# A change to a kernel

A Trainium2 kernel in Tile. Each change is traced through the code before it is run; then its result is given, and at the end why.

## The inputs

From the reference program:

~~~python
D_MODEL = 1024
BATCH = 1
SEQ = 512
DEPTH = 2
N_EVEN = (DEPTH + 1) // 2
N_ODD = DEPTH // 2
D_A = D_MODEL // 2
D_B = D_MODEL // 2
CONV_A = 31
CONV_B = 3
D_IN_EVEN = 2 * D_A + 3 * D_B
D_RNN = D_MODEL
RNN_BLOCK = 256
RNN_HEADS = D_RNN // RNN_BLOCK
CONV_C = 4
LRU_C = 8.0
N_EXPERTS = 16
N_EXPERT_GROUPS = 4
EXPERTS_PER_GROUP = N_EXPERTS // N_EXPERT_GROUPS
TOP_K = 2
D_EXPERT = D_MODEL
MOE_BLOCK = 128
LN_EPS = 1e-5
ALPHA = (2.0 * DEPTH) ** 0.25
BETA = (8.0 * DEPTH) ** -0.25
kernel_name = "hybrid_conformer_shortconv_rglru_grouped_moe_deepnorm"
_drawn_inputs = setup_inputs
def setup_inputs(seed: int = 0) -> dict:
    key = jax.random.key(seed)
    ks = jax.random.split(key, 26)
    nrm = lambda k, shape, s: jax.random.normal(k, shape, jnp.float32) * s
    a0 = jax.random.uniform(ks[19], (N_ODD, D_RNN), jnp.float32, 0.9, 0.999)
    s0 = a0 ** (1.0 / LRU_C)
    lam = jnp.log(s0) - jnp.log1p(-s0)
    return {
        "x": nrm(ks[0], (BATCH, SEQ, D_MODEL), 1.0),
        "ln1_g": 1.0 + nrm(ks[1], (DEPTH, D_MODEL), 0.02),
        "ln1_b": nrm(ks[2], (DEPTH, D_MODEL), 0.02),
        "ln2_g": 1.0 + nrm(ks[3], (DEPTH, D_MODEL), 0.02),
        "ln2_b": nrm(ks[4], (DEPTH, D_MODEL), 0.02),
        "even_w_in": nrm(ks[5], (N_EVEN, D_MODEL, D_IN_EVEN), D_MODEL ** -0.5),
        "even_a_dw": nrm(ks[6], (N_EVEN, CONV_A, D_A), CONV_A ** -0.5),
        "even_a_dw_b": nrm(ks[7], (N_EVEN, D_A), 0.02),
        "even_a_ln_g": 1.0 + nrm(ks[8], (N_EVEN, D_A), 0.02),
        "even_a_ln_b": nrm(ks[9], (N_EVEN, D_A), 0.02),
        "even_b_dw": nrm(ks[10], (N_EVEN, CONV_B, D_B), CONV_B ** -0.5),
        "even_w_out": nrm(ks[11], (N_EVEN, D_A + D_B, D_MODEL), BETA * (D_A + D_B) ** -0.5),
        "odd_w_in": nrm(ks[12], (N_ODD, D_MODEL, 2 * D_RNN), D_MODEL ** -0.5),
        "odd_c_dw": nrm(ks[13], (N_ODD, CONV_C, D_RNN), CONV_C ** -0.5),
        "odd_c_dw_b": nrm(ks[14], (N_ODD, D_RNN), 0.02),
        "odd_w_gate_a": nrm(ks[15], (N_ODD, RNN_HEADS, RNN_BLOCK, RNN_BLOCK), RNN_BLOCK ** -0.5),
        "odd_b_gate_a": nrm(ks[16], (N_ODD, RNN_HEADS, RNN_BLOCK), 0.02),
        "odd_w_gate_x": nrm(ks[17], (N_ODD, RNN_HEADS, RNN_BLOCK, RNN_BLOCK), RNN_BLOCK ** -0.5),
        "odd_b_gate_x": nrm(ks[18], (N_ODD, RNN_HEADS, RNN_BLOCK), 0.02),
        "odd_lam": lam,
        "odd_w_out": nrm(ks[20], (N_ODD, D_RNN, D_MODEL), BETA * D_RNN ** -0.5),
        "w_router": nrm(ks[21], (D_MODEL, N_EXPERTS), D_MODEL ** -0.5),
        "b_router": nrm(ks[22], (N_EXPERTS,), 0.01),
        "moe_w1": nrm(ks[23], (DEPTH, N_EXPERTS, D_MODEL, D_EXPERT), D_MODEL ** -0.5),
        "moe_w3": nrm(ks[24], (DEPTH, N_EXPERTS, D_MODEL, D_EXPERT), D_MODEL ** -0.5),
        "moe_w2": nrm(ks[25], (DEPTH, N_EXPERTS, D_EXPERT, D_MODEL), BETA * D_EXPERT ** -0.5),
    }
def setup_inputs(seed=0):
    import zlib
    import numpy as np
    out = dict(_drawn_inputs(seed))
    spreads = {}
    factors = {'even_a_ln_g': 3.03, 'even_a_ln_b': 4.335, 'odd_b_gate_a': 32.962, 'odd_b_gate_x': 8.0}
    for name, (base, spread) in spreads.items():
        noise = np.random.default_rng([zlib.crc32(name.encode()), seed]).standard_normal(out[name].shape)
        drawn = base * np.exp(spread * noise) if base else spread * noise
        out[name] = __import__('jax').numpy.asarray(drawn.astype(out[name].dtype))
    for name, factor in factors.items():
        out[name] = (out[name] * factor).astype(out[name].dtype)
    return out
~~~

## The kernel

This version passes the check below. Parts that the changes do not touch are left out, as marked.

~~~python
import math
from collections import deque
from contextlib import ExitStack
import concourse.bass as bass
import concourse.tile as tile
from concourse import mybir
from concourse.bass import ds
from concourse.masks import make_identity
from concourse._compat import with_exitstack
F32 = mybir.dt.float32
F32R = mybir.dt.float32r
BF = mybir.dt.bfloat16
I32 = mybir.dt.int32
AF = mybir.ActivationFunctionType
OP = mybir.AluOpType
AX = mybir.AxisListType
P = 128
T = 512
NT = T // P
D = 1024
KD = D // P
HALF = 512
E = 16
NG = 4
EPG = E // NG
# ... lines 26 to 122 stand in the diff
        self.dbg = dbg or {}
        self.cp = ctx.enter_context(tc.tile_pool(name="consts", bufs=1))
        self.vp = ctx.enter_context(tc.tile_pool(name="vp", bufs=NV))
        self.rp = ctx.enter_context(tc.tile_pool(name="rows", bufs=1))
        self.wp = ctx.enter_context(tc.tile_pool(name="wp", bufs=NW))
        self.sp = ctx.enter_context(tc.tile_pool(name="small", bufs=3))
# ... lines 129 to 134 stand in the diff
        return f"{s}{self.n}"
    def take(self, pool, shape, dt, s, tag):
        if self.kept is None:
            return pool.tile(list(shape), dt, name=self.nm(s), tag=tag)
        key = (tag, s, tuple(shape))
# ... lines 140 to 153 stand in the diff
    def S(self, shape, dt=F32, s="s", bufs=3):
        return self.sp.tile(shape, dt, name=self.nm(s), tag=s, bufs=bufs)
    def hilo(self, hi, lo, src, act=True):
        if act:
            self.nc.scalar.activation(hi, src, AF.Copy)
        else:
            self.nc.vector.tensor_copy(hi, src)
        self.nc.vector.tensor_tensor(lo, src, hi.bitcast(F32), op=OP.subtract)
    def identity(self):
        eye = self.W([P, P], F32, "eye")
# ... lines 164 to 166 left out
        self.ident = self.identr.bitcast(F32)
        t = self.C([P, 1])
        self.nc.scalar.activation(t, eye[:, 0:1], AF.Sigmoid)
    def consts(self):
# ... lines 171 to 174 left out
        nc.gpsimd.affine_select(out=self.tri, in_=self.ones, pattern=[[1, P]], compare_op=OP.is_gt,
                                fill=0.0, base=0, channel_multiplier=-1)
# ... lines 177 to 219 left out
        ps = self.bank([P, 2, E])
        nc.tensor.matmul(ps, one, s, start=True, stop=True)
        v.tensor_copy(self.lb, ps)
        yield
    def param_rows(self, rows, width, q):
        src = self.V([P, 1024], F32, "prow")
        self.nc.vector.memset(src[:, 0:width], 0.0)
        o = 0
        for r in rows:
            q.dma_start(src[o:o + r.shape[0], 0:width], r)
            o += r.shape[0]
        return src, width, o
# ... lines 232 to 238 stand in the diff
    def bcast_rows(self, vec, s, q=None):
        t = self.R("in" if s[0] == "g" else "out", s)
        (q or self.nc.scalar).dma_start(t, bass.AP(tensor=vec.tensor, offset=vec.offset, ap=[[0, P], [1, D]]))
        return t
    def stats(self, parts):
        st = self.S([P, 2, 6], F32, "bst", bufs=4)
        for h, q in enumerate(parts):
            self.nc.vector.bn_stats(st[:, h], q)
        return self.moments(st[:, 0:len(parts)])
    def moments(self, st):
        nc = self.nc
        mv = self.S([P, 5], F32, "mv", bufs=4)
        nc.vector.bn_aggr(mv[:, 0:2], st)
# ... lines 252 to 254 left out
    def halves(self, z, n=HALF):
        return [z[:, h * n:(h + 1) * n] for h in range(2)]
# ... lines 257 to 263 stand in the diff
                                             x[:, (2 * b + j) * P:(2 * b + j + 1) * P], self.ident)
            res.append(ps)
        return res
    def scaled(self, ps, b, gb, on_act):
        nc = self.nc
        v = self.W([P, 2, 2 * P], F32, "xv")
# ... lines 270 to 276 left out
    def split_half(self, xT, src, b, half):
# ... lines 278 to 280 left out
        hi, lo = xT[b]
# ... lines 282 to 292 left out
    def project_in(self, xT, w):
        wh, wl = w
        ps = self.bank()
# ... lines 296 to 301 left out
        ws = []
        halves[0](lambda: ws.append(get()))
        ps = [self.bank(), self.bank()]
# ... lines 305 to 315 left out
        for _ in range(min(n, len(self.wo_left))):
            self.wo[self.wo_left.pop(0)] = self.ws.get()
    def out_part(self, t, ks, mix, first, last, hs=(0, 1)):
# ... lines 319 to 325 left out
        steps = [(i, k, h) for i, k in enumerate(ks) for h in hs]
        if last and t == NT - 1:
            steps.sort(key=lambda s: s[2])
        for i, k, h in steps:
            mh, ml = mix(k, t)
            wh, wl = self.wo[k]
# ... lines 332 to 335 left out
    def out_all(self, seq, ks, mix, g, b, ops):
        ws = self.ws
        B, A = ks[:4], ks[4:]
        for w in seq.split():
# ... lines 340 to 346 left out
            elif o == "X":
                self.out_part(3, A[:n], mix, False, False)
            elif o == "Y":
                self.out_part(3, A[n:], mix, False, True)
            elif o == "f":
# ... lines 352 to 354 left out
            elif o == "r":
                self.router_tile(n, g, b)
            elif o == "w":
# ... lines 358 to 365 stand in the diff
            elif o == "L":
                ws.lead = n
                ws.later = []
# ... lines 369 to 371 left out
    def rows_begin(self, src):
        self.xsrc, self.xrows, self.z = src, {}, {}
# ... lines 374 to 381 left out
    def out_sum(self, t, h):
# ... lines 383 to 385 left out
        z, st = self.z[t]
# ... lines 387 to 393 left out
    def out_done(self, t):
        z, st = self.z[t]
        self.z[t] = z, self.moments(st)
        del self.xrows[t], self.po[t]
    def plan_even(self):
# ... lines 399 to 404 left out
        for idx, c in enumerate(self.order0):
            self.ws.plan_cols(self.I["even_w_in"][0], c)
            if 15 <= idx < 19:
                self.ws.plan_rows(self.I["even_w_out"][0], ks.pop(0))
        for k in ks:
            self.ws.plan_rows(self.I["even_w_out"][0], k)
    def korder(self, layer):
        return list(range(KD)) if layer else [4, 5, 6, 7, 0, 1, 2, 3]
    def conv_mixer(self, xT, first, prm, hook):
        nc, ws = self.nc, self.ws
        W_A, B_A, W_B = 0, 31, 34
        self.out_begin(self.korder(0))
# ... lines 417 to 423 stand in the diff
            for s in list(range(2, 31)) + [1]:
                if s == 1:
                    o = self.conv[i] = self.W([P, T], F32, "cacc")
                    nc.vector.tensor_copy(o[:, 0:1], acc[:, 0:1])
                nc.vector.scalar_tensor_tensor(o[:, s:], av[:, 0:T - s], prm[:, i, 30 - s:31 - s],
                                               acc[:, s:], op0=OP.mult, op1=OP.add)
                yield
        def conv_g(i, av):
            acc = self.W([P, T], F32, "cacc")
            nc.scalar.activation(acc, av, AF.Identity, bias=prm[:, i, B_A:B_A + 1],
# ... lines 434 to 497 left out
    def even_out(self, prm, g, b, meanwhile):
# ... lines 499 to 508 left out
        def back(t):
            ps = self.bank([P, 4, P])
            for i in range(4):
                nc.tensor.transpose(ps[:, i], nt[t][:, i * P:(i + 1) * P], self.ident)
            sl = self.W([P, 4, P], F32, "sl")
            for i in range(4):
                nc.scalar.activation(sl[:, i], ps[:, i], AF.Silu,
                                     bias=prm[:, i, BE_A:BE_A + 1], scale=prm[:, i, G_A:G_A + 1])
            am[t] = self.V([P, 2, 4, P], F32R, "mixa")
            self.hilo(am[t][:, 0], am[t][:, 1], sl)
        def mix(k, t):
# ... lines 520 to 526 stand in the diff
        self.order1 = ("x0 a0 x1 i0 x2 g0 x3 y0 x4 g1 a1 x5 y1 i1 x6 g2 y2 x7 y3 g3 o y4 o y5 o y6 o y7").split()
        w_in = I["odd_w_in"][0]
        ks = self.korder(1)
        for s in self.order1:
            n = int(s[1:] or 0)
            if s[0] == "x":
                ws.plan_cols(w_in, KD + n)
            elif s[0] == "y":
                ws.plan_cols(w_in, n)
            elif s[0] in "ai":
                w = I["odd_w_gate_a" if s[0] == "a" else "odd_w_gate_x"][0]
# ... lines 538 to 562 left out
    def rglru_mixer(self, xT, first, wa, prm, hook):
        nc, ws, v, lsc = self.nc, self.ws, self.nc.vector, self.lsc
        W_C, B_C, B_GA, B_GX = 0, 4, 5, 6
        hs, self.mixo = {}, {}
        xc, xch = {}, {}
        wg = {0: [wa]}
        ys, work = {}, deque()
# ... lines 570 to 604 left out
        def gates(h):
            tp, t1 = [], []
            for i in range(2):
                j = 2 * h + i
                got = []
                for w, bias in ((wg[h // 2][0], B_GA), (wg[h // 2][1], B_GX)):
                    wh, wl = w
                    c0, k0 = i * P, 2 * (h % 2)
# ... lines 613 to 628 left out
        for pos, item in enumerate(self.order1):
# ... lines 630 to 650 left out
            elif kind in "ai":
                if item != "a0":
                    wg.setdefault(n, []).append(ws.get())
            elif kind == "g":
                gates(n)
                if n % 2:
                    wg.pop(n // 2)
                spend(3.0)
            else:
                self.out_weights(1)
# ... lines 661 to 667 stand in the diff
            self.router_turn(t, h)
# ... lines 669 to 671 left out
        store = self.router_tile(t, g, b, True)
# ... lines 673 to 690 stand in the diff
        self.rows = []
        for layer in range(2):
            pair = [self.tc.dram_tile([T + P, D], F32, name=self.nm(s)) for s in ("x1d", "acc")]
            for d in pair:
                self.nc.scalar.dma_start(d[T:T + P], src)
            self.rows.append(pair)
    def router_turn(self, t, h):
        nc = self.nc
        if h == 0:
            self.zT = self.V([P, KD, P], F32, "zT")
        z, ps = self.z[t][0], self.bank()
# ... lines 702 to 708 left out
    def router_tile(self, t, g, b, last=False):
# ... lines 710 to 721 left out
        parts = list(zip(self.halves(x1), self.halves(g), self.halves(b)))
# ... lines 723 to 738 left out
    def route(self, meanwhile):
# ... lines 740 to 748 left out
        lg = self.logit.rearrange("p t (g e) -> p (t g) e", g=NG)
# ... lines 750 to 782 left out
        v.tensor_tensor(tg(ge), tg(ge), gm[:, :, 1:2].broadcast_to([P, NT, NG]), op=OP.is_equal)
# ... lines 784 to 790 stand in the diff
        for t in range(NT):
            nc.tensor.matmul(ps[:, 1, 0], self.ones, ab[:, t], start=(t == 0), stop=(t == NT - 1))
        self.pos = self.S([P, NT, E], F32, "pos", bufs=1)
        v.scalar_tensor_tensor(self.pos, ps[:, 0], 1.0, ab, op0=OP.add, op1=OP.mult)
# ... lines 795 to 826 left out
    def slots(self, cols, between=None):
        return self.slot_rows(cols, [self.one_hot(pos) for pos, _ in cols], between)
    def one_hot(self, pos, eng=None):
        S = self.W([P, NT, P], BF, "S")
        for t in range(NT):
            (eng or self.nc.vector).tensor_scalar(S[:, t], self.iota, pos[:, t:t + 1], None, op0=OP.is_equal)
        return S
# ... lines 834 to 840 stand in the diff
        res = [(ii[:, i:i + 1], sg[:, i:i + 1]) for i in range(n)]
        mid = 6 if between is None else 3
        for i, ((_, aux), S) in enumerate(zip(cols, hot)):
# ... lines 844 to 846 left out
        v.tensor_tensor(u[:, 0:n], u[:, 0:n], ps[:, :, 0], op=OP.add)
# ... lines 848 to 854 stand in the diff
        return res
    def gather(self, slot):
        xe = self.R("in", "xe")
        self.nc.gpsimd.indirect_dma_start(
# ... lines 859 to 926 stand in the diff
        for h in range(2):
            nc.scalar.activation(y[:, h * HALF:(h + 1) * HALF], ys[h], AF.Identity, scale=slot[1])
        nc.gpsimd.indirect_dma_start(
# ... lines 930 to 995 stand in the diff
                    nc.vector.memset(it, 0.0)
                    self.kept = {}
# ... lines 998 to 1005 stand in the diff
        nc.gpsimd.iota(it, pattern=[[1, T]], base=0, channel_multiplier=0, allow_small_or_imprecise_dtypes=True)
        self.place = self.W([P, T], F32R, "place")
        tf = self.S([P, 1], F32, "tok", bufs=1)
        nc.vector.tensor_copy(tf, tok)
        nc.vector.tensor_scalar(self.place, it, tf, None, op0=OP.is_equal)
    def base_begin(self):
        nc = self.nc
        self.bz, self.bs, self.bp, self.yhl, self.bst = [], {}, {}, {}, {}
        for t in range(NT):
            z = self.V([P, D], F32, "az")
            self.nc.gpsimd.dma_start(z, self.acc[t * P:(t + 1) * P])
            self.bz.append(z)
    def base_split(self, t):
        z = self.bz[t]
        h, l = self.V([P, D], F32R, "azh"), self.V([P, D], F32R, "azl")
        self.nc.scalar.activation(h, z, AF.Copy)
        self.nc.gpsimd.tensor_tensor(l, z, h.bitcast(F32), op=OP.subtract)
        self.bs[t] = (h, l)
        self.bz[t] = None
    def base_mm(self, t, h):
        ps = self.bp[t, h] = self.bank()
        for i, q in enumerate(self.bs[t]):
            self.nc.tensor.matmul(ps, self.identr, q[:, h * HALF:(h + 1) * HALF], start=(i == 0), stop=False)
    def share(self, h, ps, gate):
        hi, lo = self.W([P, HALF], F32R, "yh"), self.W([P, HALF], F32R, "yl")
        self.nc.scalar.activation(hi, ps, AF.Copy, scale=gate)
        self.nc.vector.scalar_tensor_tensor(lo, ps, gate, hi.bitcast(F32), op0=OP.mult, op1=OP.subtract)
        self.yhl[h] = (hi, lo)
    def total_half(self, t, h):
        ps = self.bp[t, h]
        for i, q in enumerate(self.yhl[h]):
            self.nc.tensor.matmul(ps, self.place[:, t * P:(t + 1) * P], q, start=False, stop=(i == 1))
        if h == 0:
            self.bst[t] = self.S([P, 2, 6], F32, "bst", bufs=4)
        self.nc.vector.bn_stats(self.bst[t][:, h], ps)
# ... lines 1041 to 1043 left out
    def extra(self, layer, it):
        nc, v, I = self.nc, self.nc.vector, self.I
# ... lines 1046 to 1056 left out
        er = nc.gpsimd.value_load(ei[0:1, 0:1], min_val=0, max_val=E - 1)
        v.tensor_scalar(g[:, 3:4], g[:, 0:1], -1.0, float(E), op0=OP.mult, op1=OP.add)
        v.tensor_scalar(f[:, 1], self.desc, g[:, 3:4], None, op0=OP.is_equal)
        t = self.W([P, NT, E], F32, "xp")
        v.tensor_tensor(t, self.pos, f[:, 1:2].broadcast_to([P, NT, E]), op=OP.mult)
        pos = self.S([P, NT], F32, "xpos", bufs=1)
        v.tensor_reduce(pos, t, axis=AX.X, op=OP.add)
        v.tensor_scalar(pos, pos, g[:, 2:3], None, op0=OP.add)
        ax = self.W([P, NT, 6, E], F32, "xax")
# ... lines 1066 to 1068 left out
        v.tensor_reduce(af, ax, axis=AX.X, op=OP.add)
        a6 = self.S([P, NT, 6], BF, "xa6", bufs=1)
# ... lines 1071 to 1082 stand in the diff
            self.nc.vector.tensor_copy(t[:, i], self.aux[:, i].rearrange("p e c -> p c e"))
        return t.rearrange("p t c e -> p (t c) e")
@with_exitstack
def build(ctx, tc, I, out, dbg=None, stop=None):
    k = Trunk(ctx, tc, I, out, dbg)
    nc = tc.nc
    ctx.enter_context(tc.manual_schedule())
    ws = k.ws
    k.identity()
    xt = []
    def load(ts):
        for t in ts:
            x = k.V([P, D], F32, "x")
            nc.sync.dma_start(x, I["x"][0][t * P:(t + 1) * P])
            xt.append(x)
# ... lines 1098 to 1106 stand in the diff
    load((2, 3))
    ws.pump(4)
    rows0 = k.param_rows([I["even_a_dw"][0], I["even_a_dw_b"], I["even_a_ln_g"], I["even_a_ln_b"],
                          I["even_b_dw"][0]], 512, nc.gpsimd)
    rows1 = k.param_rows([I["odd_c_dw"][0], I["odd_c_dw_b"], I["odd_b_gate_a"].rearrange("o h n -> o (h n)"),
                          I["odd_b_gate_x"].rearrange("o h n -> o (h n)"), I["odd_lam"],
                          I["ln2_g"][0:1], I["ln2_b"][0:1], I["ln1_g"], I["ln1_b"]], 1024, nc.gpsimd)
    xT = {}
    def half(h, weights=None):
        for b, ps in enumerate(k.turn_half(xt[2 * h:2 * h + 2])):
# ... lines 1117 to 1121 left out
    ws.cap = 4
    first, xT = k.project_first(xT, ws.get, (lambda w: half(0, w), lambda: half(1)))
    ws.lead = 2
    ws.ahead()
    prm, prm1 = k.C([P, 4, 37]), k.C([P, KD, 14])
    steps = []
    def hook(idx):
        if idx == 1:
            k.channel_params(*rows0, prm)
        if idx == 2:
            ws.low(nc.gpsimd)
            ws.cap = 18
        if idx == 3:
            k.consts()
            k.dram_rows(rows1[0])
        if idx == 5:
            k.channel_params(*rows1, prm1)
            steps.append(k.router_weights(prm1[:, :, 10:11], prm1[:, :, 12:13]))
            next(steps[0])
        if idx in (8, 10):
            next(steps[0])
            ws.lead = 3
        if idx == 12:
# ... lines 1145 to 1151 stand in the diff
    xT = None
# ... lines 1153 to 1159 stand in the diff
    g1 = b1 = None
    k.moe(0, lambda: None)
    x2d = tc.dram_tile([T, D], F32, name="x2d")
    xT, ns, mvs = {}, [], []
    gb = prm1[:, :, 8:10]
    def normalise(t):
        pss, mv = mvs[t]
        nc.vector.scalar_tensor_tensor(mv[:, 4:5], mv[:, 0:1], -1.0, mv[:, 3:4], op0=OP.mult, op1=OP.mult)
        n = k.V([P, D], F32, "n2")
        for q, ps in zip(k.halves(n), pss):
# ... lines 1170 to 1178 left out
    ws.lead = 1
    turned = [k.turn_half(ns[2 * h:2 * h + 2]) for h in range(2)]
    wa = []
    def get():
        w = ws.get()
        if not wa:
            wa.append(ws.get())
        return w
    def half(h, weights=None):
# ... lines 1188 to 1195 left out
    def second():
        half(1)
        ws.low(nc.vector)
        ws.lead = 2
        ws.ahead()
    first, xT = k.project_first(xT, get, (lambda w: half(0, w), second))
    ws.lead = 2
    g2 = k.bcast_rows(I["ln2_g"][0], "g2")
    b2 = k.bcast_rows(I["ln2_b"][0], "b2")
    for t in range(NT):
        nc.gpsimd.tensor_tensor(ns[t], ns[t], g2, op=OP.mult)
# ... lines 1207 to 1213 stand in the diff
        if item == "x3":
            ws.lead = 3
            steps.append(k.router_weights(prm1[:, :, 11:12], prm1[:, :, 13:14]))
            next(steps[0])
        if item in ("x6", "x7"):
            next(steps[0])
        if item == "y0":
# ... lines 1221 to 1226 stand in the diff
    k.rglru_mixer(xT, first, wa[0], prm1, hook)
    xT = None
    ws.low(nc.vector)
    ws.lead = 0
    k.rows_begin(x2d)
    k.odd_out(late[0], late[1])
    late.clear()
    gb = []
    def last_loads():
        gb.append(k.bcast_rows(I["ln2_g"][1], "g2", nc.sync))
# ... lines 1237 to 1240 left out
    for t in range(NT + 2):
        if t < NT:
            todo.append(k.total(t))
        if 0 < t <= NT:
            pss, mv = todo[t - 1]
# ... lines 1246 to 1259 left out
_OUT = ((1, 512, 1024), 'float32')
def kernel(**inputs):
# ... lines 1262 to 1272 left out
    shape, dtype = _OUT
# ... lines 1274 to 1278 left out
~~~

## The check

Each version is built for the chip and then run in the instruction-level simulator with its race detector on. The run must end, and the outputs must be finite and agree with the reference within bounds. A version can fail by a data race, a semaphore race, a deadlock, NaN or inf, wrong values, a read of memory that it has not written, or a refusal by the build. The simulator fills memory that was never written with NaN and refuses most reads of bytes that still belong to an earlier tile. Tile gives a tile its slot at its first write; tiles of one tag take their slots in the order in which the code first writes them, while other ready work may be reordered; a deadlock over slots is found when the kernel is built. The race detector takes semaphore waits and drains, with what follows from them, as order. Queue order serves between TensorE's matmuls and transposes, except in the row-tile case below; on another engine it does not order a compute instruction's write after an earlier compute instruction's read, whatever the distance. It also counts as data races, when nothing orders them, two engines on one PSUM bank and 32-partition quadrant, reads included; two matmuls from different row tiles of one tiling mode into one bank and quadrant; and two Pool instructions in which different Q7 cores both read or both write the same 16 partitions, the cores being counted from each operand's start partition. A wait on an engine's compute instruction covers its earlier compute instructions. Most reads of SBUF or PSUM bytes last written under another tensor's name are refused, padding included.

## Change 1, to the kernel above

~~~diff
--- before.py
+++ after.py
@@ -26,97 +26,147 @@
 EPS = 1e-5
 ALPHA = 4.0 ** 0.25
 LRU_C = 8.0
-NV = 42
+NV = 21
 NW = 12
 def pt(ap, p=P):
     return ap.rearrange("(k p) n -> p k n", p=p)
 class Stream:
-    def __init__(self, k, cap, q):
+    def __init__(self, k, cap, q, raws=1 << 30, his=1 << 30):
         self.k, self.cap, self.q = k, cap, q
         self.queue, self.live, self.ready = deque(), deque(), deque()
         self.lead = self.loads = self.splits = self.held = 0
-        self.lates = deque()
+        self.raws, self.his = raws, his
         self.later = None
         self.low(k.nc.vector)
-    def tile(self, n, dt, s):
-        return self.k.V([P, D], dt, s).rearrange("p (n c) -> p n c", n=n)
-    def plan(self, n, src, late=False):
-        self.queue.append((n, src, late))
+    def tile(self, big, n, dt, s):
+        t = self.k.V8([P, 2 * D], dt, s) if big else self.k.V([P, D], dt, s)
+        return t.rearrange("p (n c) -> p n c", n=n)
+    def plan(self, n, src, big=False):
+        self.queue.append((n, src, big))
     def plan_cols(self, w, c):
         self.plan(KD, pt(w)[:, :, c * P:(c + 1) * P])
     def plan_rows(self, w, k):
         self.plan(1, pt(w)[:, k:k + 1])
-    def plan_expert(self, w1, w3, w2, halves=False, late=()):
-        u = 0
-        for h in range(2):
-            for k in range(0, KD, 2):
-                for w in (w1, w3):
-                    self.plan(2, pt(w)[:, k:k + 2, h * HALF:(h + 1) * HALF], u in late)
-                    u += 1
-        if halves:
-            for h in range(2):
-                for k in range(0, KD, 2):
-                    self.plan(2, pt(w2)[:, k:k + 2, h * HALF:(h + 1) * HALF])
-        else:
-            for k in range(KD):
-                self.plan_rows(w2, k)
+    def plan_up(self, w, j):
+        self.plan(2, w[2 * j * P:2 * (j + 1) * P].rearrange("(p i) n -> p i n", i=2), True)
+    def plan_half(self, w, j, c):
+        self.plan(4, w[4 * j * P:4 * (j + 1) * P].rearrange("(p i) n -> p i n", i=4)[:, :, c * HALF:(c + 1) * HALF], True)
+    def plan_experts(self, ws, halves=True):
+        self.plan_up(ws[0][0], 0)
+        for e, (w1, w3, w2) in enumerate(ws):
+            for j in range(1, 4):
+                self.plan_up(w1, j)
+            for j in range(4):
+                self.plan_up(w3, j)
+            if e + 1 < len(ws):
+                self.plan_up(ws[e + 1][0], 0)
+            for j in range(4):
+                if halves and e + 1 == len(ws):
+                    self.plan_half(w2, j % 2, j // 2)
+                else:
+                    self.plan_up(w2, j)
     def pump(self, cap=None):
-        while self.queue and self.held < (self.cap if cap is None else cap):
-            n, src, late = self.queue.popleft()
-            if late:
-                self.live.append((n, None, []))
-                self.lates.append((src, self.live[-1][2]))
-                continue
-            raw = self.tile(n, F32, f"raw{self.loads % 6}")
+        cap = self.cap if cap is None else cap
+        while self.queue and self.held + 1 + self.queue[0][2] <= cap:
+            n, src, big = self.queue.popleft()
+            raw = self.tile(big, n, F32, f"raw{self.loads % self.raws}" if self.raws < 99 else "raw")
             self.loads += 1
             self.q.dma_start(raw, src)
-            self.live.append((n, raw, [raw]))
-            self.held += 1
-    def late(self, n):
-        for _ in range(min(n, len(self.lates))):
-            src, parts = self.lates.popleft()
-            for i in range(2):
-                parts.append(self.k.W([P, HALF], F32, "rawh"))
-                self.q.dma_start(parts[i], src[:, i])
+            self.live.append((n, raw, big))
+            self.held += 1 + big
     def split(self):
         if not self.live:
-            self.pump(1)
-        n, raw, parts = self.live.popleft()
-        wh = self.tile(n, F32R, f"wh{self.splits % 3}")
-        wl = self.tile(n, F32R, f"wl{self.splits % 3}")
+            self.pump(2)
+        n, raw, big = self.live.popleft()
+        i = self.splits % self.his if self.his < 99 else ""
+        wh, wl = self.tile(big, n, F32R, f"wh{i}"), self.tile(big, n, F32R, f"wl{i}")
         self.splits += 1
-        if raw is None:
-            his = [wh[:, i] for i in range(2)]
-            los = [wl[:, i] for i in range(2)]
+        self.held -= 1 + big
+        self.k.nc.scalar.activation(wh, raw, AF.Copy)
+        if self.later is None:
+            self.lower(wl, raw, wh)
+        elif big:
+            self.later += [(wl[:, i], raw[:, i], wh[:, i]) for i in range(n)]
         else:
-            self.held -= 1
-            his, los = [wh], [wl]
-        for lo, p, hi in zip(los, parts, his):
-            self.k.nc.scalar.activation(hi, p, AF.Copy)
-        for piece in zip(los, parts, his):
-            if self.later is None:
-                self.lower(*piece)
-            else:
-                self.later.append(piece)
-        self.lo.rotate(-1)
+            self.later.append((wl, raw, wh))
         self.pump()
         return wh, wl
     def lower(self, wl, raw, wh):
         self.lo[0].tensor_tensor(wl, raw, wh.bitcast(F32), op=OP.subtract)
+        self.lo.rotate(-1)
     def low(self, *engines):
         self.lo = deque(engines)
     def lows(self):
         for piece in self.later:
             self.lower(*piece)
-            self.lo.rotate(-1)
         self.later = None
+    def next(self):
+        return self.ready.popleft() if self.ready else self.split()
     def get(self):
-        w = self.ready.popleft() if self.ready else self.split()
+        w = self.next()
         self.ahead()
         return w
     def ahead(self):
         while len(self.ready) < self.lead and (self.live or self.queue):
             self.ready.append(self.split())
+class Block:
+    def __init__(self, k, ws, cols=2):
+        self.k, self.nc, self.ws, self.cols = k, k.nc, ws, cols
+        self.hm, self.hts = [None] * 2, {}
+    def turned(self, x, n, step):
+        ps = self.k.bank([P, 4, P])
+        v = x.rearrange("p (j c i) -> p j i c", c=P, i=step)
+        for q in range(4):
+            self.nc.tensor.transpose(ps[:, q], v[:, q // step, q % step], self.k.ident)
+        return ps
+    def rows_in(self, xe):
+        t = self.k.V8([P, 2, KD, P], F32R, "xe")
+        for h in range(2):
+            ps = self.turned(xe[:, h * HALF:(h + 1) * HALF], 4, 2)
+            self.k.hilo(t[:, 0, 4 * h:4 * h + 4], t[:, 1, 4 * h:4 * h + 4], ps)
+        self.xs = [(t[:, 0, i], t[:, 1, i]) for i in range(KD)]
+    def unit(self, pss, stat, w, first, last, after=None):
+        wh, wl = w
+        n = len(stat)
+        steps = [(a, q, i, j) for a, q in ((0, wh), (1, wh), (0, wl)) for i in range(n) for j in range(len(pss))]
+        if after is not None:
+            steps.sort(key=lambda s: s[3])
+        for c, (a, q, i, j) in enumerate(steps):
+            self.nc.tensor.matmul(pss[j], stat[i][a], q[:, i, j * HALF:(j + 1) * HALF],
+                                  start=(first and i == 0 and a == 0 and q is wh),
+                                  stop=(last and i == n - 1 and q is wl))
+            if after is not None and c % (3 * n) == 3 * n - 1:
+                after(j)
+    def w1(self, j, w=None, after=None):
+        if j == 0:
+            self.p1 = [self.k.bank(s=f"p1{h}") for h in range(2)]
+        self.unit(self.p1, self.xs[2 * j:2 * j + 2], w or self.ws.get(), j == 0, j == 3, after)
+        if j == 3:
+            for h in range(2):
+                self.hm[h] = self.k.W([P, HALF], F32, f"hs{h}")
+                self.nc.scalar.activation(self.hm[h], self.p1[h], AF.Silu)
+            self.p1 = None
+    def w3(self, j):
+        if j == 0:
+            self.p3 = [self.k.bank(s=f"p3{h}") for h in range(2)]
+        def after(h):
+            self.nc.vector.tensor_tensor(self.hm[h], self.hm[h], self.p3[h], op=OP.mult)
+        self.unit(self.p3, self.xs[2 * j:2 * j + 2], self.ws.get(), j == 0, j == 3, after if j == 3 else None)
+    def turn(self, h):
+        ps = self.turned(self.hm[h], 4, self.cols)
+        m = [self.k.W([P, 4, P], F32R, f"ht{h}{s}") for s in "hl"]
+        self.k.hilo(*m, ps)
+        for i in range(4):
+            self.hts[4 * h + i] = (m[0][:, i], m[1][:, i])
+    def w2(self, j):
+        if j == 0:
+            self.ys = [self.k.bank(s=f"p1{h}") for h in range(2)]
+        w = self.ws.get()
+        if self.cols == 2:
+            self.unit(self.ys, [self.hts[2 * j + i] for i in range(2)], w, j == 0, j == 3)
+        else:
+            c, r = j // 2, j % 2
+            self.unit([self.ys[c]], [self.hts[4 * r + i] for i in range(4)], w, r == 0, r == 1)
 class Trunk:
     def __init__(self, ctx, tc, I, out, dbg=None):
         self.tc, self.nc, self.I, self.out = tc, tc.nc, I, out
@@ -129,6 +179,7 @@
         self.pp = ctx.enter_context(tc.tile_pool(name="psum", bufs=8, space=bass.MemoryType.PSUM))
         self.n = 0
         self.kept = None
+        self.spare = {}
         self.ws = Stream(self, 4, self.nc.sync)
     def nm(self, s):
         self.n += 1
@@ -140,14 +191,30 @@
         if key not in self.kept:
             self.kept[key] = pool.tile(list(shape), dt, name=self.nm(s), tag=tag)
         return self.kept[key]
+    def V8(self, shape, dt=F32, s="v"):
+        return self.take(self.vp, shape, dt, s, "v")
     def V(self, shape, dt=F32, s="v"):
-        return self.take(self.vp, shape, dt, s, "v")
+        half = self.spare.pop(s, None)
+        if half is None:
+            t = self.V8([P, 2, D], dt, s)
+            half, self.spare[s] = t[:, 0], t[:, 1]
+        if len(shape) == 3:
+            half = half.rearrange("p (a b) -> p a b", a=shape[1])
+        elif len(shape) == 4:
+            half = half.rearrange("p (a b c) -> p a b c", a=shape[1], b=shape[2])
+        return half
     def W(self, shape, dt=F32, s="w"):
         return self.take(self.wp, shape, dt, s, "w")
     def R(self, which, s="r"):
         return self.take(self.rp, [P, D], F32, s, which)
     def bank(self, shape=(P, HALF), s="b"):
-        return self.take(self.pp, shape, F32, s, "b")
+        ps = self.take(self.pp, (P, HALF), F32, s, "b")
+        n = math.prod(shape[1:])
+        if len(shape) == 3:
+            return ps[:, 0:n].rearrange("p (a b) -> p a b", a=shape[1])
+        if len(shape) == 4:
+            return ps[:, 0:n].rearrange("p (a b c) -> p a b c", a=shape[1], b=shape[2])
+        return ps
     def C(self, shape, dt=F32, s="c"):
         n = self.nm(s)
         return self.cp.tile(shape, dt, name=n, tag=n)
@@ -232,7 +299,7 @@
     def channel_params(self, src, width, n, res):
         nc = self.nc
         for c0 in range(0, width // P, 4):
-            ps = self.bank([P, 4, P], "pp")
+            ps = self.bank([P, 4, P])
             for c in range(4):
                 nc.tensor.transpose(ps[:, c], src[:, (c0 + c) * P:(c0 + c + 1) * P], self.ident)
             nc.vector.tensor_copy(res[:, c0:c0 + 4, :], ps[:, :, 0:n])
@@ -257,7 +324,7 @@
     def turn_half(self, xs):
         res = []
         for b in range(KD // 2):
-            ps = self.bank([P, 2, 2 * P], "xp")
+            ps = self.bank([P, 2, 2 * P])
             for j in range(2):
                 for t, x in enumerate(xs):
                     self.nc.tensor.transpose(ps[:, j, t * P:(t + 1) * P],
@@ -358,8 +425,6 @@
                 self.out_weights(n)
             elif o == "R":
                 self.router_begin()
-            elif o == "l":
-                ws.late(n)
             elif o == "c":
                 ws.cap = n
                 ws.pump()
@@ -417,7 +482,7 @@
         self.mixb, self.conv = {}, {}
         todo, active = deque(), []
         def conv_v(i, av):
-            acc = self.bank(s="cv")
+            acc = self.bank()
             nc.scalar.activation(acc, av, AF.Identity, bias=prm[:, i, B_A:B_A + 1],
                                  scale=prm[:, i, W_A + 30:W_A + 31])
             o = acc
@@ -520,7 +585,7 @@
             if k < 4:
                 return am[t][:, 0, k], am[t][:, 1, k]
             return tuple(self.mixb[k][:, j, t * P:(t + 1) * P] for j in range(2))
-        seq = ("n0 n1 B0 k0 n2 B1 k1 n3 B2 m k2 G3 w1 k3 H3 c23 A0 f0 l0 R A1 f1 l2 r0 A2 f2 l2 r1 c27 X2 r2 c28 L3 Y2")
+        seq = ("n0 n1 B0 k0 n2 B1 k1 n3 B2 m k2 G3 w1 k3 H3 c22 A0 f0 R A1 f1 r0 A2 f2 r1 c24 X2 r2 c25 L2 Y2")
         self.out_all(seq, self.korder(0), mix, g, b, {"n": norm, "k": back, "m": lambda n: meanwhile()})
     def plan_odd(self):
         I, ws = self.I, self.ws
@@ -661,7 +726,7 @@
         spend(1000)
     def out_end(self, t, g, b):
         ws = self.ws
-        ws.cap = 27 if self.rows else 27
+        ws.cap = 24
         ws.pump()
         for h in range(2):
             self.out_sum(t, h)
@@ -673,18 +738,15 @@
         def meanwhile():
             ws.ahead()
             store()
-            ws.late(len(ws.lates))
-            ws.cap = 27 if self.rows else 27
             ws.pump()
-            ws.lead = 2
         self.route(meanwhile)
     def odd_out(self, g, b):
         def mix(k, t):
             return tuple(self.mixo[k][:, j, t * P:(t + 1) * P] for j in range(2))
-        seq = ("c16 B0 B1 B2 G3 w1 H3 c24 A0 f0 l0 R A1 f1 l2 r0 A2 f2 l2 r1 c24 X2 r2 c28 L3 Y2")
+        seq = ("c12 B0 B1 B2 G3 w1 H3 c20 A0 f0 R A1 f1 r0 A2 f2 r1 c22 X2 r2 c24 L2 Y2")
         self.out_all(seq, self.korder(1), mix, g, b, {})
     def router_begin(self):
-        self.lg = self.bank([P, NT, E], "lg")
+        self.lg = self.bank([P, NT, E])
         self.logit = self.S([P, NT, E], F32, "pos", bufs=1)
         self.x1d, self.acc = self.rows.pop(0)
     def dram_rows(self, src):
@@ -784,7 +846,7 @@
         ab = s(4, BF)
         v.tensor_tensor(ab, f, b(ge, EPG), op=OP.mult)
         ab = ab.rearrange("p (t g) e -> p t (g e)", g=NG)
-        ps = self.bank([P, 2, NT, E], "ps")
+        ps = self.bank([P, 2, NT, E])
         nc.tensor.matmul(ps[:, 0], self.tri, ab, start=True, stop=False)
         for t in range(1, NT):
             nc.tensor.matmul(ps[:, 0, t:], self.ones, ab[:, 0:NT - t], start=False, stop=(t == NT - 1))
@@ -834,7 +896,7 @@
     def slot_rows(self, cols, hot, between=None):
         nc, v = self.nc, self.nc.vector
         n = len(cols)
-        ps = self.bank([P, n, 6], "sl")
+        ps = self.bank([P, n, 6])
         ii = self.S([P, 4], I32, "ii", bufs=8)
         u = self.S([P, 4], F32, "su", bufs=3)
         sg = self.S([P, 4], F32, "sg", bufs=8)
@@ -848,7 +910,7 @@
         v.tensor_tensor(ii[:, 0:n], u[:, 0:n], ps[:, :, 1], op=OP.add)
         if between is not None:
             between(res)
-            ps = self.bank([P, n, 6], "sl")
+            ps = self.bank([P, n, 6])
             for t in range(NT):
                 nc.tensor.matmul(ps[:, 0, mid:], S[:, t], aux(t)[:, mid:], start=(t == 0), stop=(t == NT - 1))
         v.tensor_reduce(sg[:, 0:n], ps[:, :, 3:6], axis=AX.X, op=OP.add)
@@ -859,68 +921,6 @@
             out=xe, out_offset=None, in_=self.x1d[:, :],
             in_offset=bass.IndirectOffsetOnAxis(ap=slot[0], axis=0))
         return xe
-    def expert_in(self, xe):
-        nc = self.nc
-        th = self.V([P, KD, P], F32R, "xeh")
-        tl = self.V([P, KD, P], F32R, "xel")
-        for h in range(2):
-            ps = self.bank([P, 4, P])
-            for i in range(4):
-                k = 4 * h + i
-                nc.tensor.transpose(ps[:, i], xe[:, k * P:(k + 1) * P], self.ident)
-            self.hilo(th[:, 4 * h:4 * h + 4], tl[:, 4 * h:4 * h + 4], ps)
-        return th, tl
-    def mm_unit(self, pss, stat, w, first, last):
-        nc = self.nc
-        wh, wl = w
-        n = len(stat)
-        for a, q, end in ((0, wh, False), (1, wh, False), (0, wl, True)):
-            for i in range(n):
-                for j, ps in enumerate(pss):
-                    nc.tensor.matmul(ps, stat[i][a], q[:, i, j * HALF:(j + 1) * HALF],
-                                     start=(first and i == 0 and a == 0 and not end),
-                                     stop=(last and i == n - 1 and end))
-    def expert(self, xeT, get, hook, halves=False):
-        nc = self.nc
-        th, tl = xeT
-        xs = [(th[:, k], tl[:, k]) for k in range(KD)]
-        hts, hm, ys = {}, {}, None
-        def hidden(h, p1, p3):
-            s = self.W([P, HALF], F32, f"hs{h}")
-            nc.scalar.activation(s, p1, AF.Silu)
-            nc.vector.tensor_tensor(s, s, p3, op=OP.mult)
-            hm[h] = s
-        def turn(h):
-            ps = self.bank([P, 4, P])
-            for i in range(4):
-                nc.tensor.transpose(ps[:, i], hm[h][:, i * P:(i + 1) * P], self.ident)
-            m = [self.W([P, 4, P], F32R, f"ht{h}{s}") for s in "hl"]
-            self.hilo(*m, ps)
-            for i in range(4):
-                hts[4 * h + i] = (m[0][:, i], m[1][:, i])
-        for u in range(24):
-            w = get()
-            if u < 16:
-                h, k, which = u // 8, u % 8 // 2 * 2, u % 2
-                if u % 8 == 0:
-                    p13 = [self.bank(s="p1"), self.bank(s="p3")]
-                self.mm_unit([p13[which]], xs[k:k + 2], w, k == 0, k == KD - 2)
-                if u % 8 == 7:
-                    hidden(h, *p13)
-            else:
-                if u == 16:
-                    ys = [self.bank(s="y0"), self.bank(s="y1")]
-                if halves:
-                    k = (u - 16) % 4 * 2
-                    self.mm_unit([ys[(u - 16) // 4]], [hts[k], hts[k + 1]], w, k == 0, k == KD - 2)
-                else:
-                    self.mm_unit(ys, [hts[u - 16]], w, u == 16, u == 23)
-            if u == 11:
-                turn(0)
-            if u == 17:
-                turn(1)
-            hook(u, ys)
-        return ys
     def scatter(self, ys, slot):
         nc = self.nc
         y = self.R("out", "y")
@@ -930,66 +930,73 @@
             out=self.acc[:, :], out_offset=bass.IndirectOffsetOnAxis(ap=slot[0], axis=0),
             in_=y, in_offset=None, compute_op=OP.add)
     def moe(self, layer, loaded):
-        nc, tc = self.nc, self.tc
-        slots, nxt = {}, {}
+        nc, tc, ws = self.nc, self.tc, self.ws
+        slots, hot = {}, []
         def fill(es, between=None, hot=None):
             cols = [(self.pos[:, :, e], lambda t, e=e: self.aux[:, t, e]) for e in es]
             res = self.slot_rows(cols, hot, between) if hot else self.slots(cols, between)
             slots.update(zip(es, res))
+        xe = []
         def first(res):
-            nxt["xe"] = self.gather(res[0])
-            self.ws.low(nc.gpsimd)
-            self.ws.lows()
-            self.ws.low(nc.vector)
+            xe.append(self.gather(res[0]))
+            ws.low(nc.gpsimd, nc.vector)
+            ws.lows()
+            ws.low(nc.vector)
             self.gates_out()
         fill([0], first)
         self.extra_blocks()
         fill([1, 2, 3])
-        nxt[0] = self.expert_in(nxt.pop("xe"))
-        self.ws.cap = 33
-        self.ws.pump()
+        nxt = Block(self, ws)
+        nxt.rows_in(xe.pop())
+        ws.cap = 22
+        ws.pump()
+        nxt.w1(0)
         for e in range(E):
-            def hook(u, ys):
-                if u == 0 and e + 1 < E:
-                    nxt["xe"] = self.gather(slots[e + 1])
-                if u == 4 and e % 4 == 1 and e + 3 < E:
-                    nxt["hot"] = [self.one_hot(self.pos[:, :, i], nc.gpsimd) for i in range(e + 3, e + 7)]
-                if u == 10 and e % 4 == 1 and e + 3 < E:
-                    fill(list(range(e + 3, e + 7)), hot=nxt.pop("hot"))
-                if u == 20 and e + 1 < E:
-                    nxt[e + 1] = self.expert_in(nxt.pop("xe"))
-                if e == E - 2:
-                    if u == 0:
-                        self.ws.cap = 12
-                    if u == 20:
-                        self.place_rows(slots[E - 1][0])
-                if e == E - 1:
-                    gate = slots[E - 1][1]
-                    if u == 5:
-                        self.base_begin()
-                    if 17 <= u < 21:
-                        self.base_split(u - 17)
-                    if u == 16:
-                        loaded()
-                    if u == 20:
-                        self.share(0, ys[0], gate)
-                    if u == 22:
-                        for t in range(NT):
-                            self.base_mm(t, 0)
-                    if u == 21:
-                        self.ws.lead = 0
-                    if u == 23:
-                        for t in range(NT):
-                            self.total_half(t, 0)
-                    if u == 23:
-                        for t in range(NT - 1):
-                            self.base_mm(t, 1)
-                        self.share(1, ys[1], gate)
-                        self.base_mm(NT - 1, 1)
-                        self.ws.lead = 4
-                        self.ws.later = []
-                        self.ws.ahead()
-            ys = self.expert(nxt.pop(e), self.ws.get, hook, e == E - 1)
+            cur, last = nxt, e == E - 1
+            if not last:
+                xe = self.gather(slots[e + 1])
+            if e < 12:
+                q = e // 4 * 4 + 4 + 2 * (e % 4)
+                if e % 4 < 2:
+                    hot += [self.one_hot(self.pos[:, :, i], nc.gpsimd) for i in (q, q + 1)]
+                if e % 4 == 2:
+                    q = e // 4 * 4 + 4
+                    fill(list(range(q, q + 4)), hot=hot)
+                    hot = []
+            if e == E - 2:
+                ws.cap = 10
+            cur.w1(1)
+            cur.w1(2)
+            if last:
+                self.base_begin()
+            cur.w1(3)
+            cur.w3(0)
+            cur.w3(1)
+            if not last:
+                nxt = Block(self, ws, 4 if e == E - 2 else 2)
+                nxt.rows_in(xe)
+            cur.w3(2)
+            cur.w3(3)
+            cur.turn(0)
+            if last:
+                cur.turn(1)
+                for t in range(2):
+                    self.base_split(t)
+            else:
+                nxt.w1(0, ws.next(), lambda h: h or cur.turn(1))
+                ws.ahead()
+            cur.w2(0)
+            if last:
+                loaded()
+                self.base_split(2)
+            cur.w2(1)
+            if e == E - 2:
+                self.place_rows(slots[E - 1][0])
+            if last:
+                break
+            cur.w2(2)
+            cur.w2(3)
+            self.scatter(cur.ys, slots.pop(e))
             if e == E - 2:
                 with tc.If(self.nextra > 0):
                     it = self.S([P, 1], F32, "it", bufs=1)
@@ -998,8 +1005,24 @@
                     with tc.For_i(0, self.nextra, 1):
                         self.extra(layer, it)
                     self.kept = None
-            if e < E - 1:
-                self.scatter(ys, slots.pop(e))
+        gate = slots[E - 1][1]
+        self.base_split(3)
+        self.share(0, cur.ys[0], gate)
+        ws.lead = 1
+        cur.w2(2)
+        ws.lead = 0
+        for t in range(NT):
+            self.base_mm(t, 0)
+        cur.w2(3)
+        for t in range(NT):
+            self.total_half(t, 0)
+        for t in range(NT - 1):
+            self.base_mm(t, 1)
+        self.share(1, cur.ys[1], gate)
+        self.base_mm(NT - 1, 1)
+        ws.lead = 4
+        ws.later = []
+        ws.ahead()
     def place_rows(self, tok):
         nc = self.nc
         it = self.W([P, T], F32, "it")
@@ -1071,12 +1094,17 @@
         v.tensor_copy(a6, af)
         slot, = self.slots([(pos, lambda t: a6[:, t])])
         xe = self.gather(slot)
-        st = Stream(self, 4, nc.gpsimd)
-        st.lead = 2
-        st.plan_expert(*(I[n][layer][ds(er, 1)].rearrange("o k n -> (o k) n")
-                         for n in ("moe_w1", "moe_w3", "moe_w2")))
+        st = Stream(self, 4, nc.gpsimd, 3, 2)
+        st.lead = 1
+        st.plan_experts([[I[n][layer][ds(er, 1)].rearrange("o k n -> (o k) n")
+                          for n in ("moe_w1", "moe_w3", "moe_w2")]], False)
         st.pump()
-        self.scatter(self.expert(self.expert_in(xe), st.get, lambda u, ys: None), slot)
+        b = Block(self, st)
+        b.rows_in(xe)
+        for step in (b.w1, b.w3, b.turn, b.w2):
+            for j in range(2 if step == b.turn else 4):
+                step(j)
+        self.scatter(b.ys, slot)
     def auxT(self):
         t = self.W([P, NT, 6, E], F32, "xat")
         for i in range(NT):
@@ -1098,9 +1126,7 @@
     load((0, 1))
     k.plan_even()
     for layer in range(2):
-        for e in range(E):
-            ws.plan_expert(I["moe_w1"][layer][e], I["moe_w3"][layer][e], I["moe_w2"][layer][e], e == E - 1,
-                           [u - 24 * e for u in (5, 10, 15, 25)])
+        ws.plan_experts([[I[n][layer][e] for n in ("moe_w1", "moe_w3", "moe_w2")] for e in range(E)])
         if layer == 0:
             k.plan_odd()
     ws.pump(1)
@@ -1145,7 +1171,7 @@
             ws.lead = 2
             ws.low(nc.gpsimd, nc.vector)
         if idx == 14:
-            ws.cap = 18
+            ws.cap = 10
         if idx == 19:
             ws.lead = 0
     k.conv_mixer(xT, first, prm, hook)
@@ -1153,7 +1179,7 @@
     g1 = k.bcast_rows(I["ln1_g"][0], "g1")
     b1 = k.bcast_rows(I["ln1_b"][0], "b1")
     ws.low(nc.vector)
-    ws.lead, ws.cap = 0, 21
+    ws.lead, ws.cap = 0, 13
     k.rows_begin(I["x"][0])
     ws.pump()
     k.even_out(prm, g1, b1, lambda: k.lru_scale(prm1[:, :, 7]))
@@ -1207,7 +1233,7 @@
         nc.gpsimd.tensor_tensor(ns[t], ns[t], b2, op=OP.add)
         nc.gpsimd.dma_start(x2d[t * P:(t + 1) * P], ns[t])
     ns = mvs = turned = g2 = b2 = None
-    ws.cap = 10
+    ws.cap = 6
     ws.low(nc.vector)
     late, steps = [], []
     def hook(item):
@@ -1221,6 +1247,8 @@
             ws.low(nc.gpsimd, nc.vector)
         if item == "y3":
             ws.lead = 2
+        if item == "y6":
+            ws.lead, ws.cap = 1, 4
         if item == "y4":
             late.append(k.bcast_rows(I["ln1_g"][1], "g1"))
             late.append(k.bcast_rows(I["ln1_b"][1], "b1"))
~~~

### Trace

1. The diff, hunk by hunk.
   - `NV = 21`; `Stream` loses `late` and gains `big` tiles, `raws` and `his`; the expert plans become 8 KiB row-pair loads; new class `Block`.
   - `V8` and `spare` added: `V` hands out halves of `[P, 2, D]` tiles, tag "v". `bank` always takes `(P, HALF)` and slices it, tag "b".
   - Bank names dropped in several callers; the `l` operation removed; new cap and lead numbers.
   - `expert_in`, `mm_unit` and `expert` removed; the `moe` loop rewritten, with the first `w1` unit of the next expert issued inside the current one; `scatter` moves ahead of the `If`.
   - `extra` uses `Stream(self, 4, nc.gpsimd, 3, 2)` and a `Block`.

2. Space. 42 slots of 4 KiB become 21 slots of 8 KiB: 168 KiB per partition both ways. No other pool grows.

3. Does consumption match the plan order? `plan_experts` queues w1[0] unit 0; then per expert w1 1..3, w3 0..3, the next w1 0, w2 0..3. `moe` runs `nxt.w1(0)` before the loop; then `cur.w1(1..3)`, `cur.w3(0..3)`, `nxt.w1(0, ws.next(), ...)`, `cur.w2(0..3)`. At e=0, e=7 and e=14 the order is equal. At e=15 there is no next unit, and `if e + 1 < len(ws)` skips it in the plan too. The extra stream has one expert: w1 0..3, w3, w2, as its step loop reads them.

4. Do rows match the stationary operands? `plan_up` puts row 256j+2p+i on partition p. `turned(x, 4, 2)` reads elements 256j+2c+i of a 512-wide half and stores q=2j+i, so `xs[2j:2j+2]` holds exactly those rows. For the second half, q=0 is row 512, unit j=2. For the last expert `plan_half(w2, j % 2, j // 2)` puts row 512r+4p+i; `turned(..., 4, 4)` gives element 4c+i, stored in `hts[4h+i]`; `w2` uses `c, r = j // 2, j % 2`. The `Block` built at e=14 has cols 4; the extra passes `halves=False` with cols 2. All pairs agree.

5. Accumulation flags in `unit`. With n=2 and two banks there are 12 steps. `start` is true only for a=0, wh, i=0, once per bank; `stop` for i=1, wl. Sorting by s[3] is stable, so start remains first within each bank. `after` fires at c=5 with j=0 and c=11 with j=1, when that bank's group is complete for w3(3). Each open group has a bank of its own, so no `first_mm` clears another open group's bits, the hazard of the Trainium skill's PSUM page.

6. PSUM slots. Could held `Block` attributes starve tag "b"? `cur.p3` is never cleared, and cur.p3, cur.ys and nxt.p1 would be 6 banks, plus 5 kept ones in the extra (b, p10, p11, p30, p31) = 11. But in the version before, both `ys` stayed bound at u=23 while four `bp[t, 0]` and three `bp[t, 1]` were opened: nine names on 8 banks, and it built. So a bank is released after its last access, not with its name. During the extra the live ones are nxt.p1 (2) plus 5 = 7. At the end: four bp[t,0], three bp[t,1] and ys[1] are 8; `share(1, ...)` frees ys[1] before `base_mm(NT - 1, 1)`. It fits.

7. The same rule for "rows" with bufs=1: `xe = self.gather(slots[e + 1])` runs while the old name is bound, but its last reads, the transposes in `rows_in`, came earlier. Closed.

8. W slots, 12. Four one-hots live from e%4=0 to 2, plus hs0, hs1 and four ht tiles: 10. The next hs are written after the previous w2. At e=14 there are no one-hots; `place` and `it` add two.

9. Slots of experts. e=0 makes hot 4,5 and e=1 6,7; e=2 fills 4..7; e=3 gathers `slots[4]`. The last round: e=8 and 9 make 12..15, e=10 fills, e=11 gathers 12. Nothing is read before being filled. The `ii` tiles have 8 buffers, so the fill finds a slot while expert 3's index is still live.

10. Halves of V. Who writes a half, and can a leftover half hold a slot through the MoE? Small raws per even layer: 20 column chunks (2560/128) plus 8 rows = 28, even. Odd: 8 x, 8 y, 4 gate loads, 8 rows = 28, even, so "raw", "wh" and "wl" leave no spare. "x", "mixa", "zT", "n2", "az", "azh" and "azl" come in fours, "prow" in two. Each half is filled whole (or over `width` for prow, read only there).

11. V slots in the MoE. cap 22 gives at most 11 big raws; one being split 1; three hi/lo pairs (lead 2 plus one in use) 6; two xe 2: 20 of 21. During the extra: cap 10 gives 5, ready 4, nxt xe 1, kept raw 3, wh/wl 4, xe 1: 18. At e=15: 5 raws, 6 hi/lo, xe 1, az 2, azh/azl 4: 18, plus a raw in split: 19. Closed. The conv and RG-LRU phases cannot be totalled; their lines are left out.

12. Stream in the extra: his=2, lead=1. The first get splits wh0, then wh1; the unit reads wh0; the next get pops wh1 and rewrites wh0 after that unit was issued, and Tile tracks the write after read. raws=3 with at most 2 held: the third name is loaded while raw0 is still read, no clash. `split` with an empty queue calls `pump(2)`, enough for a big tile since held is then 0.

13. Deferred lows. `L2` sets `later = []`; `meanwhile` splits; `first` sets gpsimd and vector and calls `lows()`, which writes every wl piece before `nxt.w1(0)`. Both engines read SBUF only.

14. Scatter moved before the `If`: the accumulating DMA into `acc` must be ordered with the extra's scatter and must precede `base_begin`. All go through the `acc` dram tile, whose accesses Tile orders by semaphores, as the skill's DMA page requires for accumulates. `share(0, cur.ys[0], gate)` reads after w2(1), which stops bank 0's group; w2(2) and w2(3) write only ys[1].

15. Operands: transposes read fp32 from SBUF at step 2 or 4 elements into PSUM; gpsimd lows and one-hots touch SBUF only; the `tensor_tensor` of `hm` has one PSUM input. Legal.

16. Weighing. No certain fault was met. The riskiest new access is the halved V tile, where one late half holds a pair's slot; the even counts of step 10 and the 20-of-21 sum of step 11 close it for the MoE, while the mixer phases rest on left-out lines. The forecast is a pass, with a slot deadlock as the residual risk.

Verdict before the run: it passes the check (chance of passing: 77 in 100).

### Result

The version passed the check. It also gave the right result on a Trainium2 chip.

## Why change 1 passed

A near version deadlocked:

~~~text
DeadlockException: Deadlock detected!
Tile sl940_5939 (needed by I-5881, BassTileConditionalBlock from kernel.py::993) is waiting for a slot of tag 'b' of pool 'psum' (bufs=8); only 4 of that tag's slots are held (by p1909_5777, p1910_5778, y0916_5805, y1917_5806), but this control-flow block can't start until as many are free as its body uses.
If the tiles on a line above must be live at the same time, raise bufs= for their tag or give some of them another tag.
  line 1294, in kernel: with _tile.TileContext(nc) as tc:
~~~

From that version to this one (the hunks that bear on the fault; 15 others are left out):

~~~diff
--- before.py
+++ after.py
@@ -139,5 +140,5 @@
     def w1(self, j, w=None, after=None):
         if j == 0:
-            self.p1 = [self.k.bank(s="p1") for _ in range(2)]
+            self.p1 = [self.k.bank(s=f"p1{h}") for h in range(2)]
         self.unit(self.p1, self.xs[2 * j:2 * j + 2], w or self.ws.get(), j == 0, j == 3, after)
         if j == 3:
@@ -148,5 +149,5 @@
     def w3(self, j):
         if j == 0:
-            self.p3 = [self.k.bank(s="p3") for _ in range(2)]
+            self.p3 = [self.k.bank(s=f"p3{h}") for h in range(2)]
         def after(h):
             self.nc.vector.tensor_tensor(self.hm[h], self.hm[h], self.p3[h], op=OP.mult)
@@ -160,5 +161,5 @@
     def w2(self, j):
         if j == 0:
-            self.ys = [self.k.bank(s="y0"), self.k.bank(s="y1")]
+            self.ys = [self.k.bank(s=f"p1{h}") for h in range(2)]
         w = self.ws.get()
         if self.cols == 2:
@@ -208,5 +209,11 @@
         return self.take(self.rp, [P, D], F32, s, which)
     def bank(self, shape=(P, HALF), s="b"):
-        return self.take(self.pp, shape, F32, s, "b")
+        ps = self.take(self.pp, (P, HALF), F32, s, "b")
+        n = math.prod(shape[1:])
+        if len(shape) == 3:
+            return ps[:, 0:n].rearrange("p (a b) -> p a b", a=shape[1])
+        if len(shape) == 4:
+            return ps[:, 0:n].rearrange("p (a b c) -> p a b c", a=shape[1], b=shape[2])
+        return ps
     def C(self, shape, dt=F32, s="c"):
         n = self.nm(s)
@@ -890,5 +897,5 @@
         nc, v = self.nc, self.nc.vector
         n = len(cols)
-        ps = self.bank([P, n, 6], "sl")
+        ps = self.bank([P, n, 6])
         ii = self.S([P, 4], I32, "ii", bufs=8)
         u = self.S([P, 4], F32, "su", bufs=3)
@@ -990,4 +997,5 @@
             cur.w2(2)
             cur.w2(3)
+            self.scatter(cur.ys, slots.pop(e))
             if e == E - 2:
                 with tc.If(self.nextra > 0):
@@ -998,5 +1006,4 @@
                         self.extra(layer, it)
                     self.kept = None
-            self.scatter(cur.ys, slots.pop(e))
         gate = slots[E - 1][1]
         self.base_split(3)
~~~

The near version failed on PSUM tag "b" (`bufs=8`) at `with tc.If(self.nextra > 0):` in round e=14. The message gives the rule: a control-flow block cannot start until as many slots are free as its body uses.

In the near version four slots were held: two `p1` tiles, likely `nxt.p1`, and `y0` and `y1`, likely `cur.ys`. The readers of `cur.ys` are in `self.scatter(cur.ys, slots.pop(e))`, which stood after the block. The block waited for those slots, and their release waited for code behind the block.

`take` keys kept tiles by tag, name and shape, so the near body's printed calls made six: "sl", "b", `p1`, `p3`, `y0`, `y1`, against four free. The message does not print the body's count.

This version scatters before the `If`, so only the two `p1` banks of the next expert stay held and six slots are free. `bank` now always takes `(P, HALF)`, "sl" became "b", and `w2` reuses the names `p10` and `p11`. The body then uses five: b, p10, p11, p30, p31. Renaming alone would leave five against four free (not run).

The per-half names matter too: under `kept`, `bank(s="p1")` twice would return one tile for both halves.

The trace in hindsight. The forecast was right. Step 6 decided it: two held plus five in the body is 7 of 8. It does not name the line that makes this true, the scatter before the `If`; step 14 treats that move only as DRAM order.

Step 8 is false in "Four one-hots live from e%4=0": two are made at e%4=0 and two more at e%4=1, so four live only from e%4=1. Its 10 stands only as an upper bound for those tiles.

Step 12 is wrong in "`split` with an empty queue calls `pump(2)`": the test is `if not self.live:`, and with an empty `queue` `pump` would load nothing. Its conclusion, that `held` is then 0 and a big tile fits, stands.

The pass shows that the V slots suffice, in the mixer phases too, which steps 11 and 16 left on omitted lines; it does not check the sums of step 11 one by one.

To carry over. When tiles are held across a Tile control-flow block, count the distinct kept keys of its body against the slots free at its start, and check that the last reader of each outer tile whose slot the body needs is issued before the block.
